# An attention block, then two layers of FFN, mixer and FFN

A Trainium2 kernel in Tile, and a series of changes to it. Each change is traced through the code, then its result is given.

The kernel runs `block1`, then for each of two layers an FFN, a mixer and a second FFN over 512 tokens kept as four tiles of 128. Activations and weights are split into a high and a low part, and `mm3` forms each such product from three matmuls that accumulate in a PSUM bank. In `mixer` the residual goes to `xd` in DRAM, `heads` and `scan` are generators that `weave` steps in turn, and `later` with `flush` delays work such as `turned`, which writes scan results into chunks 2 to 5 of `xTh` and `xTl`. `ac` projects chunks 0, 1, 6 and 7, adds the residual and stores the sum in `yd`, which is reloaded into `xr` before the last projection, `lnorm` and the transposes for the next stage. Tile's dependency tracking and the slots of each tag order the engines.

## The inputs

The reference program's inputs, by name, type and shape:

~~~text
x: float32 [1, 512, 1024]
norm_gain: float32 [1, 1024]
w_in: float32 [1, 1024, 8448]
q_norm_a: float32 [1, 64]
k_norm_a: float32 [1, 64]
q_norm_b: float32 [1, 64]
k_norm_b: float32 [1, 64]
sink_a: float32 [1, 8]
rel_bias: float32 [32, 32]
w_branch_a: float32 [1, 512, 1024]
w_branch_b: float32 [1, 512, 1024]
b_merge: float32 [1, 2, 1024]
w_out: float32 [1, 1024, 1024]
ffn1_w1_2: float32 [2, 1024, 2816]
ffn1_w3_2: float32 [2, 1024, 2816]
ffn1_w2_2: float32 [2, 2816, 1024]
ln1_g_2: float32 [2, 1024]
ln1_b_2: float32 [2, 1024]
w_in_2: float32 [2, 1024, 3360]
sgu_ln_g_2: float32 [2, 256]
sgu_ln_b_2: float32 [2, 256]
sgu_w_2: float32 [2, 4, 128, 128]
sgu_b_2: float32 [2, 4, 128]
gdn_conv_w_2: float32 [2, 4, 1536]
gdn_a_log_2: float32 [2, 8]
gdn_dt_bias_2: float32 [2, 8]
gdn_norm_g_2: float32 [2, 64]
gla_gate_up_2: float32 [2, 16, 128]
gla_gate_b_2: float32 [2, 128]
gla_norm_g_2: float32 [2, 64]
w_out_2: float32 [2, 1024, 1024]
ln2_g_2: float32 [2, 1024]
ln2_b_2: float32 [2, 1024]
ffn2_w1_2: float32 [2, 1024, 2816]
ffn2_w3_2: float32 [2, 1024, 2816]
ffn2_w2_2: float32 [2, 2816, 1024]
ln3_g_2: float32 [2, 1024]
ln3_b_2: float32 [2, 1024]
~~~

## The kernel

This version passes the check below. Parts that the changes do not touch are left out, as marked.

~~~python
import math
from contextlib import ExitStack
import numpy as np
import concourse.bass as bass
import concourse.tile as tile
from concourse import mybir
from concourse.masks import make_identity
from concourse._compat import with_exitstack
F32 = mybir.dt.float32
F32R = mybir.dt.float32r
BF16 = mybir.dt.bfloat16
I32 = mybir.dt.int32
AF = mybir.ActivationFunctionType
ALU = mybir.AluOpType
AX = mybir.AxisListType
PSUM = bass.MemoryType.PSUM
DRAM = bass.MemoryType.DRAM
T = 512
D = 1024
NT = 4
NEG = -1e30
ALPHA = (2.0 * 2) ** 0.25
BIAS_SPECS = (
# ... lines 24 to 28 left out
def _t5_bucket(rel):
    half, max_exact = 16, 8
    ret = (rel > 0).astype(np.int64) * half
    n = np.abs(rel)
    nf = np.maximum(n, max_exact).astype(np.float32)
    large = max_exact + (np.log(nf / np.float32(max_exact)) / np.float32(math.log(1024 / max_exact))
                         * np.float32(half - max_exact)).astype(np.int32)
    large = np.minimum(large, half - 1)
    return ret + np.where(n < max_exact, n, large)
def _onehot():
    oh = np.zeros((64, 4, 512), np.float32)
    for g, (w, off, stride, lim, mult) in enumerate(BIAS_SPECS):
        for i in range(w + 127):
            rel = (w - 1 - i) + off
            if abs(rel) <= lim and rel % mult == 0:
                oh[int(_t5_bucket(np.array(rel * stride))), g, i] = 1.0
            else:
                oh[32, g, i] = 1.0
    return oh
def _pairsel():
    e = np.zeros((128, 4, 128), np.float32)
    for p in range(4):
        for j in range(2):
            e[2 * p + j, p, j * 64:(j + 1) * 64] = 1.0
    return e
# ... lines 54 to 70 left out
def _blockdiag():
    return (np.arange(128)[:, None] // 32 == np.arange(256)[None, :] // 64).astype(np.float32)
def _gather():
    g = np.zeros((128, 15, 128), np.float32)
    for m in range(15):
        for j in range(128):
            g[16 * (j // 16) + m, m, j] = 1.0
    return g
CONSTS = {"c_onehot": _onehot(), "c_pairsel": _pairsel(), "c_masks": _masks(), "c_blockdiag": _blockdiag(),
          "c_gather": _gather()}
def build(ctx, tc, A, out, stage="all"):
    nc = tc.nc
    V, S, G, PE = nc.vector, nc.scalar, nc.gpsimd, nc.tensor
    const = ctx.enter_context(tc.tile_pool(name="const", bufs=1))
    xpool = ctx.enter_context(tc.tile_pool(name="xT", bufs=1))
    ident = const.tile([128, 128], F32, name="ident")
    make_identity(nc, ident)
    mhalf = const.tile([128, 1], F32, name="mhalf")
    nwt = const.tile([128, 4, 2, 16], F32, name="nwt")
    G.memset(mhalf, -0.5)
    xTh = xpool.tile([128, 8, T], F32R, name="xTh")
    xTl = xpool.tile([128, 8, T], F32R, name="xTl")
    uid = [0]
    def weights(es, nst, nw, side="left"):
        return pool(es, nm("w"), side), nst, nw
    def nm(s):
        uid[0] += 1
        return f"{s}{uid[0]}"
    def pool(es, name, side="left"):
        return es.enter_context(tc.tile_pool(name=name, bufs=1, side=side, reuse_waits="tile"))
    def mm(o, a, b, start=True, stop=True):
        PE.matmul(o, a, b, start=start, stop=stop)
    B = {}
    def banks(es, **n):
        B.clear()
        for name, bufs in n.items():
            B[name] = es.enter_context(tc.tile_pool(name=nm("ps" + name), bufs=bufs, space=PSUM, reuse_waits="tile"))
    def bank(name):
        return B[name].tile([128, 512], F32, tag="bank", name=nm(name))
    def mmbank():
        return bank("mm")
    def mxbank():
        return bank("mx")
    def bcast(t, n, total_shape=None):
        return t.unsqueeze(len(t.shape)).to_broadcast(list(t.shape) + [n])
    def rows(src):
        n = src.shape[-1]
        return bass.AP(tensor=src.tensor, offset=src.offset, ap=[[0, 128], [1, n]])
    def powhalf(o, i, mul, add):
        n = o.shape[-1]
        if n == 1:
            G.tensor_scalar(out=o, in0=i, scalar1=mul, scalar2=add, op0=ALU.mult, op1=ALU.add)
            G.tensor_tensor(out=o, in0=o, in1=mhalf, op=ALU.pow)
            return
        uid[0] += 1
        x, t = (nwt[:, uid[0] % 4, j, 0:n] for j in range(2))
        V.tensor_scalar(out=x, in0=i, scalar1=mul, scalar2=add, op0=ALU.mult, op1=ALU.add)
        V.tensor_scalar(out=o.bitcast(I32), in0=x.bitcast(I32), scalar1=-0.5, scalar2=1597463007.0, op0=ALU.mult, op1=ALU.add)
        for _ in range(3):
            V.tensor_mul(t, o, o)
            V.scalar_tensor_tensor(out=t, in0=t, scalar=-0.5, in1=x, op0=ALU.mult, op1=ALU.mult)
            V.scalar_tensor_tensor(out=o, in0=t, scalar=1.5, in1=o, op0=ALU.add, op1=ALU.mult)
    def split(hi, lo, src, eng=None):
        S.activation(hi, src, AF.Copy)
        V.tensor_sub(lo, src, hi.bitcast(F32))
    class Piece:
        def __init__(self, src, k0, nk, c0, ncol, w=None):
            wp, nst, nw = w or WP
            self.hk = nk // 2
            self.parts = []
            for h in range(2):
                r = (k0 + h * self.hk) * 128
                st = wp.tile([128, self.hk, ncol], F32, tag="wst", name=nm("wst"), bufs=nst)
                nc.sync.dma_start(st, src[r:r + self.hk * 128, c0:c0 + ncol].rearrange("(k p) c -> p k c", p=128))
                hi = wp.tile([128, self.hk, ncol], F32R, tag="wh", name=nm("wh"), bufs=nw)
                lo = wp.tile([128, self.hk, ncol], F32R, tag="wl", name=nm("wl"), bufs=nw)
                split(hi, lo, st)
                self.parts.append((hi, lo))
        def at(self, k):
            hi, lo = self.parts[k // self.hk]
            return hi[:, k % self.hk, :], lo[:, k % self.hk, :]
    WP = weights(ctx, 2, 4)
    later = []
    def flush():
        todo = later[:]
        later.clear()
        for f in todo:
            f()
    def mm3(o, ah, al, bh, bl, start, stop):
        mm(o, al, bh, start, False)
        mm(o, ah, bl, False, False)
        mm(o, ah, bh, False, stop)
    def ws_block(src, c0, nm_, sink, nk=8, xh=None, xl=None):
        xh = xTh if xh is None else xh
        xl = xTl if xl is None else xl
        for m in range(0, nm_, 2):
            g = min(2, nm_ - m)
            pc = Piece(src, 0, nk, c0 + m * 128, g * 128)
            ps = [mmbank() for _ in range(g)]
            for kh in range(0, nk, pc.hk):
                for j in range(g):
                    for k in range(kh, kh + pc.hk):
                        wh, wl = pc.at(k)
                        mm3(ps[j], wh[:, j * 128:(j + 1) * 128], wl[:, j * 128:(j + 1) * 128],
                            xh[:, k, :], xl[:, k, :], k == 0, k == nk - 1)
            flush()
            for j in range(g):
                sink(m + j, ps[j])
    def as_pieces(src, c0, ncol, nk=8):
        per = 4 if ncol > 256 else 8
        return [Piece(src, k1, min(per, nk - k1), c0, ncol) for k1 in range(0, nk, per)]
    def as_block(src, c0, ncol, sink, tok, nk=8, xh=None, xl=None, pcs=None):
        xh = xTh if xh is None else xh
        xl = xTl if xl is None else xl
# ... lines 185 to 197 left out
    def nat(t):
        return slice(t * 128, (t + 1) * 128)
    def perm(t):
        return slice(t, T, 4)
    def to_T(src, t):
        for h in range(2):
            half_T(src, t, h)
    def half_T(src, t, h):
        ps = mxbank()
        for j in range(4):
            PE.transpose(ps[:, j * 128:(j + 1) * 128], src[:, (4 * h + j) * 128:(4 * h + j + 1) * 128], ident)
        pv = ps.rearrange("p (k c) -> p k c", k=4)
        split(xTh[:, 4 * h:4 * h + 4, nat(t)], xTl[:, 4 * h:4 * h + 4, nat(t)], pv)
    def open_xr(side):
        A["xres"] = ExitStack()
        A["xr"] = pool(A["xres"], nm("xr"), side).tile([128, NT, D], F32, name=nm("xr"))
    def block1(ahead):
# ... lines 215 to 219 left out
        dp = ctx.enter_context(tc.tile_pool(name="b1d", bufs=1, space=DRAM))
        with tc.tile_pool(name="b1n", bufs=4, side="right", reuse_waits="tile") as np_:
            gb = np_.tile([128, D], F32, tag="gb", name="gb", bufs=1)
            nc.scalar.dma_start(gb, rows(A["norm_gain"][0]))
            for t in range(NT):
                xt = np_.tile([128, D], F32, tag="xt", name=nm("xt"))
                nc.sync.dma_start(xt, A["x"][0, nat(t), :])
                hn = np_.tile([128, D], F32, tag="hn", name=nm("hn"))
                ss = np_.tile([128, 1], F32, tag="ss", name=nm("ss"))
                S.activation(hn, xt, AF.Square, accum_out=ss)
                rs = np_.tile([128, 1], F32, tag="rs", name=nm("rs"))
# ... lines 231 to 237 left out
        for br in "ab":
            g = op.tile([128, 2], F32, name=f"gqk{br}")
# ... lines 240 to 242 left out
            o = op.tile([128, 1], F32, name=f"gq{br}")
# ... lines 244 to 246 left out
        sinkb = op.tile([128, 8], F32, name="sinkb")
        nc.sync.dma_start(sinkb, rows(A["sink_a"][0]))
        scr = dp.tile([4, 8, 512], F32, name="scr")
        with tc.tile_pool(name="b1b", bufs=1, side="right", reuse_waits="tile") as bp:
            oh = bp.tile([64, 4, 512], F32, name="oh")
            nc.scalar.dma_start(oh, A["c_onehot"])
            rb = bp.tile([64, 32], F32, name="rb")
            V.memset(rb[32:64], NEG)
            nc.scalar.dma_start(rb[0:32], A["rel_bias"])
            for g in range(4):
                ps = mxbank()
                mm(ps[0:8, :], rb[:, 8 * g:8 * g + 8], oh[:, g, :])
                vt = bp.tile([8, 512], F32, tag="vt", name=nm("vt"), bufs=2)
                S.activation(vt, ps[0:8, :], AF.Copy)
                nc.scalar.dma_start(scr[g], vt)
        psel = op.tile([128, 4, 128], F32R, name="psel")
        with tc.tile_pool(name="b1e", bufs=1, side="right", reuse_waits="tile") as ep:
            e32 = ep.tile([128, 4, 128], F32, name="e32")
            nc.scalar.dma_start(e32, A["c_pairsel"])
            S.activation(psel, e32, AF.Copy)
        oT = [op.tile([128, 4, T], F32, name=f"oT{g}") for g in range(4)]
        mst = [op.tile([128, 4, 8], F32, name=f"mst{g}") for g in range(4)]
        dst = [op.tile([128, 4, 8], F32, name=f"dst{g}") for g in range(4)]
        es1 = ExitStack()
        ap = pool(es1, "b1a")
        kbd = ap.tile([128, 4, 2, T], F32, name="kbd")
# ... lines 273 to 275 left out
        qT = ap.tile([128, 4, T], F32, name="qT")
        def headnorm(ps, nh, outs=None):
            w = nh * 64
            qn = ap.tile([128, 512], F32, tag="qn", name=nm("qn"), bufs=4)
            S.activation(qn[:, 0:w], ps, AF.Copy)
            sq = ap.tile([128, 512], F32, tag="sq", name=nm("sq"), bufs=1)
            S.activation(sq[:, 0:w], qn[:, 0:w], AF.Square)
            ss = ap.tile([128, 8], F32, tag="ss", name=nm("ss"), bufs=3)
            V.tensor_reduce(out=ss[:, 0:nh], in_=sq[:, 0:w].rearrange("p (h d) -> p h d", h=nh), axis=AX.X, op=ALU.add)
            rs = ap.tile([128, 8], F32, tag="rs", name=nm("rs"), bufs=3)
# ... lines 286 to 290 left out
        def group(g):
# ... lines 292 to 298 left out
            bias = ap.tile([128, 8, W], F32, tag="bias", name=nm("bias"), bufs=1)
            nc.scalar.dma_start(bias, bass.AP(tensor=scr.tensor, offset=scr.offset + g * 8 * 512,
                                              ap=[[1, 128], [512, 8], [1, W]]))
            def put_q(t, ps):
                qn = headnorm(ps, 8)
                def post():
                    tp = mxbank()
                    for p in range(4):
                        PE.transpose(tp[:, p * 128:(p + 1) * 128], qn[:, p * 128:(p + 1) * 128], ident)
                    S.activation(qT[:, :, nat(t)], tp.rearrange("a (p c) -> a p c", p=4), AF.Copy, scale=gq[br])
                later.append(post)
            v = {}
            def put_k(t, ps):
                qn = headnorm(ps, 8)
                def post():
                    tp = mxbank()
                    for p in range(4):
                        PE.transpose(tp[:, p * 128:(p + 1) * 128], qn[:, p * 128:(p + 1) * 128], ident)
                    tv = tp.rearrange("a (p c) -> a p c", p=4)
                    S.activation(kbd[0:64, :, 0, nat(t)], tv[0:64], AF.Copy)
                    V.tensor_copy(kbd[64:128, :, 1, nat(t)], tv[64:128])
                later.append(post)
            def put_v(t, ps):
                v[t] = ap.tile([128, 512], F32, tag="v", name=nm("v"), bufs=7)
                S.activation(v[t][:, 0:ps.shape[-1]], ps, AF.Copy)
            def put_kva(t, ps):
                kd = ap.tile([128, 2, 2, 64], F32, tag="kd", name=nm("kd"), bufs=2)
                headnorm(ps[:, 0:128], 2, [kd[:, :, j, :] for j in range(2)])
                def post():
                    tp = mxbank()
                    for k in range(2):
                        PE.transpose(tp[:, k * 128:(k + 1) * 128], kd[:, k].rearrange("p j d -> p (j d)"), ident)
                    tv = tp[:, 0:256].rearrange("a (p c) -> a p c", p=2)
                    S.activation(kbd[0:64, 0:2, 0, nat(t)], tv[0:64], AF.Copy)
                    V.tensor_copy(kbd[64:128, 0:2, 1, nat(t)], tv[64:128])
                later.append(post)
                put_v(t, ps[:, 128:256])
# ... lines 336 to 342 left out
            if g == 1:
                vsh = []
                for s in range(5):
                    vs = ap.tile([128, 512], F32, tag="v", name=nm("vsh"), bufs=7)
# ... lines 347 to 356 left out
            def span(t):
                if g >= 2:
                    return 0, 128, t * 128
                k0 = t * 128 + off
                return max(0, -k0), min(W, T - k0), k0
            nmx, es, ets, oacc = {}, {}, {}, {}
            def scores(t, p):
                lo, hi, k0 = span(t)
                w = hi - lo
                if p == 0:
                    nmx[t] = ap.tile([128, 8], F32, tag="nmx", name=nm("nmx"), bufs=3)
                e = es[t, p] = ap.tile([128, 2, W], F32, tag="e", name=nm("e"), bufs=4)
# ... lines 369 to 396 left out
            def chunks(t):
                lo, hi, _ = span(t)
                return (lo // 128, -(-hi // 128)) if g == 0 else (0, nchunk)
            def turn(t, p):
# ... lines 401 to 403 left out
                eTs = ets[t, p] = ap.tile([128, 2, 3, 128], F32, tag="eT", name=nm("eT"), bufs=3)
# ... lines 405 to 441 left out
        m1, d1 = (op.tile([128, 4, 8], F32, name=n) for n in ("m1", "d1"))
        for g in range(4):
            group(g)
            if g == 1:
                md = dp.tile([2, T, 8], F32, name="md")
# ... lines 447 to 450 left out
        for br, c0 in (("a", 5376), ("b", 5888)):
            gates[br] = op.tile([128, 4, T], F32, name=f"gate{br}")
            def put_gate(p, ps, br=br):
                S.activation(gates[br][:, p, :], ps, AF.Copy)
# ... lines 455 to 461 left out
        def headrows(src, g):
            ps = mxbank()
            for t in range(NT):
                PE.transpose(ps[0:8, nat(t)], src[:, t, :], ident)
            ch = cp.tile([128, T], F32R, name=f"ch{g}")
            cl = cp.tile([128, T], F32R, name=f"cl{g}")
            G.memset(ch.bitcast(F32), 0.0)
            G.memset(cl.bitcast(F32), 0.0)
            split(ch[0:8], cl[0:8], ps[0:8, :])
            chl[g] = (ch, cl)
        ea = cp.tile([128, 4, 8], F32, name="ea")
# ... lines 473 to 478 left out
        mx = cp.tile([128, 4, 8], F32, name="mxall")
        V.tensor_max(mx, mg_[1], mg_[2])
        V.tensor_max(mx, mx, mg_[3])
        den = cp.tile([128, 4, 8], F32, name="den")
# ... lines 483 to 492 left out
        bm = yp.tile([128, 16], F32, name="bm")
# ... lines 494 to 496 left out
        for br in "ab":
            yh[br] = yp.tile([128, 4, T], F32R, name=f"yh{br}")
            yl[br] = yp.tile([128, 4, T], F32R, name=f"yl{br}")
            gt = gates[br].rearrange("p k c -> p (k c)")
            S.activation(gt, gt, AF.Silu)
        def gate(br, groups):
            for p in range(4):
                y = cp.tile([128, T], F32, tag="y", name=nm("y"), bufs=3)
                for i, g in enumerate(groups):
# ... lines 506 to 510 left out
                    else:
                        o = y if i == 0 else cp.tile([128, T], F32, tag="y2", name=nm("y2"), bufs=3)
# ... lines 513 to 525 left out
        mh = mp.tile([128, 8, T], F32R, name="mh")
        ml = mp.tile([128, 8, T], F32R, name="ml")
        sgm = {}
        def merge_gates(mg):
            for b in range(2):
                def sink(m, ps, b=b):
                    i = b * 8 + mg + m
                    s = sgm[i] = yp.tile([128, T], F32, tag="sgm", name=nm("sgm"), bufs=8)
                    S.activation(s, ps, AF.Sigmoid, bias=bm[:, i:i + 1])
                ws_block(w_in, 6400 + b * 1024 + mg * 128, 2, sink)
        def merge(mg):
            def sink_a(m, ps):
                V.tensor_mul(sgm[mg + m], sgm[mg + m], ps)
            def sink_b(m, ps):
                a, b = sgm[mg + m], sgm[8 + mg + m]
                V.tensor_mul(b, b, ps)
                G.tensor_tensor(out=a, in0=a, in1=b, op=ALU.add)
                split(mh[:, mg + m, :], ml[:, mg + m, :], a)
            ws_block(A["w_branch_a"][0], mg * 128, 2, sink_a, nk=4, xh=yh["a"], xl=yl["a"])
            ws_block(A["w_branch_b"][0], mg * 128, 2, sink_b, nk=4, xh=yh["b"], xl=yl["b"])
# ... lines 546 to 555 left out
        for h in range(2):
            def sink(t, ps, h=h):
                xs = xr[:, t, h * 512:(h + 1) * 512]
                V.tensor_add(xs, xs, ps)
                def post():
                    half_T(xr[:, t, :], t, h)
                    S.activation(xs, xs, AF.Copy, scale=2 * ALPHA)
                later.append(post)
# ... lines 564 to 568 left out
    def lnorm(t, po, scale, g, b, pl, done):
        xs = A["xr"][:, t, :]
        st = pl.tile([128, 4], F32, tag="lnst", name=nm("lnst"), bufs=2)
        s0, s1, nmu, rs = (st[:, i:i + 1] for i in range(4))
        hs = [slice(h * 512, (h + 1) * 512) for h in range(2)]
        for h in range(2):
            V.tensor_tensor_reduce(out=xs[:, hs[h]], in0=po(h), in1=xs[:, hs[h]], scale=scale, scalar=0.0 if h == 0 else s0,
                                   op0=ALU.add, op1=ALU.add, accum_out=s0 if h == 0 else s1)
        V.tensor_scalar(out=nmu, in0=s1, scalar1=-1.0 / D, scalar2=None, op0=ALU.mult)
        xn = pl.tile([128, D], F32, tag="lnx", name=nm("lnx"), bufs=1)
        sq = pl.tile([128, D], BF16, tag="lnq", name=nm("lnq"), bufs=1)
        S.activation(sq, xs, AF.Square, bias=nmu, accum_out=rs)
        powhalf(rs, rs, 1.0 / D, 1e-5)
        V.scalar_tensor_tensor(out=xn, in0=xs, scalar=nmu, in1=g, op0=ALU.add, op1=ALU.mult)
        for h in range(2):
            V.scalar_tensor_tensor(out=xs[:, hs[h]], in0=xn[:, hs[h]], scalar=rs, in1=b[:, hs[h]], op0=ALU.mult, op1=ALU.add)
            if done:
                done(t, h)
    def put_out(t, h):
        hc = slice(h * 512, (h + 1) * 512)
        nc.sync.dma_start(out[0, nat(t), hc], A["xr"][:, t, hc])
    def ln_rows(pl, names, l):
        o = []
        for n in names:
            r = pl.tile([128, D], F32, name=nm("lnr"))
            nc.scalar.dma_start(r, rows(A[n][l]))
            o.append(r)
        return o
    def next_tile(t, scale):
        to_T(A["xr"][:, t, :], t)
        S.activation(A["xr"][:, t, :], A["xr"][:, t, :], AF.Copy, scale=scale)
    def open_ffn(l, f, pre=None):
        es, w = pre[0:2] if pre else (ExitStack(), None)
        w = w or weights(es, 3, 5, "right")
        return es, w, [Piece(A[f"{f}_{n}_2"][l], 0, 8, 0, 256, wp) for n, wp in (("w1", w), ("w3", WP if pre else w))], []
    def hidden_tiles(pl, bufs):
        return tuple(pl.tile([128, 2, T], F32R, tag=n, name=nm(n), bufs=bufs) for n in ("hh", "hl"))
    def prod(o, pc, j, n0, n1):
        for k in range(8):
            wh, wl = pc.at(k)
            mm3(o, wh[:, j * 128:(j + 1) * 128], wl[:, j * 128:(j + 1) * 128], xTh[:, k, n0:n1],
                xTl[:, k, n0:n1], k == 0, k == 7)
    def act(sa, pa, pb, oh, ol):
        S.activation(sa, pa, AF.Silu)
        V.tensor_mul(sa, sa, pb)
        split(oh, ol, sa)
    def hidden_half(pl, pre, n0, bufs):
        if not pre[3]:
            pre[3].extend(hidden_tiles(pl, bufs))
        hh, hl = pre[3]
        ab = [mmbank().rearrange("p (j n) -> p j n", j=2) for _ in range(2)]
        for i in range(2):
            for j in range(2):
                prod(ab[i][:, j, :], pre[2][i], j, n0, n0 + 256)
        sa = pl.tile([128, T], F32, tag="sa", name=nm("sa"), bufs=min(bufs, 2)).rearrange("p (j n) -> p j n", j=2)
        act(sa, ab[0], ab[1], hh[:, :, n0:n0 + 256], hl[:, :, n0:n0 + 256])
    def ffn(l, f, ln, pre, ahead=None, scale=None):
# ... lines 626 to 633 left out
        def hidden(c):
# ... lines 635 to 640 left out
            for j in range(2):
# ... lines 642 to 644 left out
                act(fp.tile([128, T], F32, tag="sa", name=nm("sa"), bufs=2), ab[0], ab[1], hh[:, j, :], hl[:, j, :])
            return hh, hl
        for cs in ((0,), (1, 2), (3, 4), (5, 6), (7, 8), (9, 10)):
            hs = [hidden(c) for c in cs]
            p2 = [Piece(w2, 2 * c, 2, 0, 1024, wf if c == 10 else WP) for c in cs]
            if 10 in cs and ahead:
                nxt = ahead(pre)
            nk = 2 * len(cs)
            for t in range(NT):
                pos = []
                for h in range(2):
                    po = mxbank()
                    for k in range(nk):
                        hh, hl = hs[k // 2]
                        wh, wl = p2[k // 2].at(k % 2)
                        mm3(po, hh[:, k % 2, nat(t)], hl[:, k % 2, nat(t)], wh[:, h * 512:(h + 1) * 512],
                            wl[:, h * 512:(h + 1) * 512], k == 0, k == nk - 1)
                    pos.append(po)
                    if 10 not in cs:
                        xs = xr[:, t, h * 512:(h + 1) * 512]
                        V.tensor_add(xs, xs, po)
                if 10 in cs:
                    if t > 0 and ahead:
                        next_tile(t - 1, scale)
                    lnorm(t, lambda h: pos[h], 0.5, g, b, fp, None if ahead else put_out)
        if ahead:
            next_tile(3, scale)
        esf.close()
        if not nxt or nxt[0] is not es:
            es.close()
        return nxt
    def hview(ap_, h):
        return ap_.rearrange("p (h d) -> p h d", h=h)
    def mixer(l, pre, ahead=None, scale=None):
        w = A["w_in_2"][l]
        esw = ExitStack()
        banks(esw, mm=3, gd=3, fl=2)
        B["mx"] = B["fl"]
        es0 = ExitStack()
        dp = es0.enter_context(tc.tile_pool(name=nm("mixd"), bufs=1, space=DRAM))
        od = dp.tile([T, 2, 256], F32, name=nm("od"))
        xd = dp.tile([T, D], F32, name=nm("xd"))
        yd = dp.tile([T, D], F32, name=nm("yd"))
        for t in range(NT):
            nc.scalar.dma_start(xd[nat(t), :], A["xr"][:, t, :])
        A["xres"].close()
        M = pool(es0, nm("mix"))
        mk = M.tile([128, 2, 128], F32, name=nm("mk"))
# ... lines 693 to 695 left out
        def gates_(n):
            return M.tile([128, NT, 8], F32, name=nm(n))
        beta, lg, eg, ekd, beg, gts, egq, ekl, ekh = (gates_(n) for n in ("beta", "lg", "eg", "ekd", "beg", "gts", "egq", "ekl", "ekh"))
        ekd2 = (ekl, ekh)
        esc = ExitStack()
        C = pool(esc, nm("mixc"), "right")
        es1 = ExitStack()
        P1 = pool(es1, nm("mixa"))
        mk1 = P1.tile([128, 4, 128], F32, name=nm("mk"))
        nc.scalar.dma_start(mk1, A["c_masks"][:, 0:4])
        tri, ch0, ch1, triu = (mk1[:, i] for i in range(4))
        def flat(a):
            return a.rearrange("p t c -> p (t c)")
        def softplus_neg(o, z):
            V.scalar_tensor_tensor(out=o, in0=z, scalar=-1.0, in1=z, op0=ALU.mult, op1=ALU.min)
            S.activation(o, o, AF.Exp)
            S.activation(o, o, AF.Ln, bias=1.0)
        msc = P1.tile([128, NT, 800], F32, name=nm("msc"))
        def put0(t, ps):
            S.activation(msc[:, t, 0:512], ps, AF.Copy)
        def put1(t, ps):
            S.activation(msc[:, t, 512:800], ps, AF.Copy)
        as_block(w, 2560, 512, put0, nat, pcs=pre)
        as_block(w, 3072, 288, put1, nat)
        dtb = P1.tile([128, 2, 8], F32, name=nm("dtb"))
# ... lines 721 to 726 left out
        zd = P1.tile([128, NT, 8], F32, name=nm("zd"))
# ... lines 728 to 749 left out
        gup = P1.tile([16, 128], F32, name=nm("gup"))
        nc.scalar.dma_start(gup, A["gla_gate_up_2"][l])
        gbr = P1.tile([128, 128], F32, name=nm("gbr"))
        nc.scalar.dma_start(gbr, rows(A["gla_gate_b_2"][l]))
        gng = P1.tile([128, 64], F32, name=nm("gng"))
        nc.scalar.dma_start(gng, rows(A["gla_norm_g_2"][l]))
        bd = P1.tile([128, 256], F32, name=nm("bd"))
        nc.scalar.dma_start(bd, A["c_blockdiag"])
        qb = P1.tile([128, NT, 4, 128], F32, name=nm("qb"))
# ... lines 759 to 761 left out
        def g1(n, *shape):
            return P1.tile([128, *shape], F32, name=nm("gl" + n))
        def g2(n, *shape, bufs=2):
            return P1.tile([128, *shape], F32, tag=f"gl{n}", name=nm("gl" + n), bufs=bufs)
# ... lines 766 to 768 left out
        glT = P1.tile([16, T], F32, name=nm("glT"))
# ... lines 770 to 848 left out
        ws = P1.tile([128, 4, 128], F32, name=nm("ws"))
# ... lines 850 to 855 left out
        sb4 = P1.tile([4, 128], F32, name=nm("sb4"))
# ... lines 857 to 859 left out
        sbT = P1.tile([128, 4], F32, name=nm("sbT"))
        S.activation(sbT, ps[:, 0:4], AF.Copy)
        lgr = P1.tile([128, 2, 256], F32, name=nm("lgr"))
        nc.scalar.dma_start(lgr[:, 0, :], rows(A["sgu_ln_g_2"][l]))
        nc.scalar.dma_start(lgr[:, 1, :], rows(A["sgu_ln_b_2"][l]))
        aa = P1.tile([128, NT, 512], F32, name=nm("aa"))
        def put_a(t, ps):
            S.activation(aa[:, t], ps, AF.Copy)
# ... lines 868 to 870 left out
        mv = P1.tile([128, NT, 2], F32, name=nm("amv"))
        rs = P1.tile([128, NT], F32, name=nm("ars"))
# ... lines 873 to 888 left out
        cw48 = C.tile([48, 128], F32, name=nm("cw48"))
# ... lines 890 to 892 left out
        cw = C.tile([128, 4, 12], F32, name=nm("cw"))
        S.activation(cw.rearrange("p k c -> p (k c)"), ps[:, 0:48], AF.Copy)
        gng2 = M.tile([128, 1], F32, name=nm("gng2"))
# ... lines 896 to 898 left out
        def put_qkv(kind, p, ps):
            if kind == 3:
                if p % 2 == 0:
                    zs[p // 2] = (M if p else C).tile([128, 2, T], F32, name=nm("zs"))
                S.activation(zs[p // 2][:, p % 2], ps, AF.Silu)
                return
            c = kind * 4 + p
            y = C.tile([128, T], F32, tag="cy", name=nm("cy"), bufs=3)
            S.activation(y, ps, AF.Copy, scale=cw[:, 3, c:c + 1])
            for k in (2, 1, 0):
                d = 3 - k
                V.scalar_tensor_tensor(out=y[:, d:T], in0=ps[:, 0:T - d], scalar=cw[:, k, c:c + 1], in1=y[:, d:T],
                                       op0=ALU.mult, op1=ALU.add)
            S.activation(y, y, AF.Silu)
            def post():
                tp = bank("fl")
                for t in range(NT):
                    PE.transpose(tp[:, nat(t)], y[:, nat(t)], ident)
                tv = tp.rearrange("a (t j d) -> a t j d", t=NT, j=2)
                if kind == 2:
                    vk[p] = C.tile([128, NT, 2, 2, 64], F32, tag="vk", name=nm("vk"), bufs=3)
                    V.tensor_tensor(out=vk[p][:, :, :, 0, :], in0=tv,
                                    in1=beta[:, :, 2 * p:2 * p + 2].unsqueeze(3).to_broadcast([128, NT, 2, 64]), op=ALU.mult)
                    return
                o = C.tile([128, NT, 2, 64], F32, tag="tk", name=nm("tk"), bufs=4)
                S.activation(o, tv, AF.Square)
                ss = C.tile([128, 8], F32, tag="css", name=nm("css"), bufs=2)
                V.tensor_reduce(out=ss, in_=o.rearrange("a t j d -> a (t j) d"), axis=AX.X, op=ALU.add)
                powhalf(ss, ss, 1.0, 1e-6)
                V.tensor_tensor(out=o, in0=tv, in1=ss.rearrange("a (t j) -> a t j", j=2).unsqueeze(3).to_broadcast([128, NT, 2, 64]),
                                op=ALU.mult)
                (qtok if kind == 0 else ktok)[p] = o
            later.append(post)
        es3 = ExitStack()
        P3 = pool(es3, nm("mixs"))
        es2 = ExitStack()
        P2 = pool(es2, nm("mixb"))
        gth = P2.tile([128, 15, 128], F32, name=nm("gth"))
        nc.scalar.dma_start(gth, A["c_gather"])
        mvz = P2.tile([128, NT, 2, 2, 2, 64], F32, name=nm("mvz"))
        for t in range(NT):
            G.memset(mvz[:, t], 0.0)
        ms32s = [P2.tile([128, 8, 128], F32, name=nm("ms32")) for _ in range(2)]
        y32s = [P2.tile([128, 8, 128], F32, name=nm("y32")) for _ in range(2)]
        ssts = [[P3.tile([128, 128], F32, name=nm("sst")) for _ in range(2)] for _ in range(2)]
        us = [P3.tile([128, NT, 128], F32, name=nm("u")) for _ in range(2)]
        for i in range(2):
            for a in (ms32s[i], y32s[i], *ssts[i]):
                G.memset(a, 0.0)
        def t2(n):
            return P2.tile([128, NT, 2, 64], F32, tag="t2", name=nm(n), bufs=5)
        def sm(n, wd):
            return P2.tile([128, 8, wd], F32, tag=f"sm{wd}", name=nm(n), bufs=6)
        def t3(n, tag, shape, bufs=2):
            return P3.tile(shape, F32, tag=tag, name=nm(n), bufs=bufs)
        def units(a):
            return a.rearrange("p t j d -> p (t j d)")
        wT, qT, ub, kd, PT = {}, {}, {}, {}, {}
        def heads(p):
            hs = slice(2 * p, 2 * p + 2)
            k, q, ms32, y32 = ktok[p], qtok[p], ms32s[p % 2], y32s[p % 2]
            wT[p], qT[p] = t3("wT", "wT", [128, T]), t3("qT", "qT", [128, T])
            ub[p], kd[p] = t3("ub", "ub", [128, NT, 2, 64]), t3("kd", "kd", [128, NT, 2, 2, 64])
            c64 = [128, NT, 2, 64]
            def perhead(a):
                return a[:, :, hs].unsqueeze(3).to_broadcast(c64)
            def overhead(a):
                return a.unsqueeze(1).unsqueeze(1).to_broadcast(c64)
            lgm = t2("lgm")
            E = PT[p] = t3("PT", "PT", [128, NT, 2, 64], 4)
            V.tensor_tensor(out=lgm, in0=overhead(mle), in1=perhead(lg), op=ALU.mult)
            ps = bank("gd")
            mm(ps, suf, units(lgm))
            S.activation(units(E), ps, AF.Exp)
            yield 1
            bk = t2("bk")
            V.tensor_tensor(out=bk, in0=k, in1=perhead(beta), op=ALU.mult)
# ... lines 976 to 1063 left out
            vs = P2.tile([128, 8, 2, 64], F32, tag="vs", name=nm("vs"), bufs=2)
            fs = vks.rearrange("a t j w d -> a (t j) w d")
            wk = t2("wk")
            for lhs, rhs, o in ((y32, fs, vs), (ms32, vs, fs), (y32, fs, None)):
                for hh in range(2):
# ... lines 1069 to 1075 left out
                    else:
                        pw = pv.rearrange("a (u w d) -> a u w d", u=4, w=2)
                        for wi, dst_ in ((1, wk), (0, ub[p])):
                            V.tensor_tensor(out=dst_[:, 2 * hh:2 * hh + 2].rearrange("a t j d -> a (t j) d"),
                                            in0=vs[:, h4, wi, :], in1=pw[:, :, wi, :], op=ALU.subtract)
                    yield 1
            for src, dst_ in ((wk, wT[p]), (q, qT[p])):
                tp = bank("gd")
                for t in range(NT):
                    PE.transpose(tp[:, nat(t)], src[:, t].rearrange("a j d -> a (j d)"), ident)
                S.activation(dst_, tp, AF.Copy)
                yield 1
        pos = {}
        def scan(p):
            sst, u = ssts[p % 2], us[p % 2]
            for t in range(NT):
                G.memset(u[64:128, t], 0.0)
            for n in range(8):
                t, a = n // 2, n % 2
                if n % 4 == 0 and p % 2 == 0:
                    pos[p // 2, n // 4] = bank("fl")
                po = pos[p // 2, n // 4]
                c0 = (p % 2) * 256 + (t % 2) * 128
                first, last = p % 2 == 0 and n % 4 < 2, p % 2 == 1 and n % 4 > 1
                r = slice(64 * a, 64 * a + 64)
                tk = slice(64 * n, 64 * n + 64)
                so, sn = sst[n % 2], sst[(n + 1) % 2]
                ps = bank("gd")
                ubt = ub[p][r, t].rearrange("a j d -> a (j d)")
                if n == 0:
                    V.tensor_copy(u[r, t], ubt)
                else:
                    mm(ps[r, 0:128], wT[p][:, tk], so)
                    V.tensor_tensor(out=u[r, t], in0=ubt, in1=ps[r, 0:128], op=ALU.subtract)
                    mm(po[r, c0:c0 + 128], qT[p][:, tk], so, first, False)
                yield 1
                if n < 7:
                    mm(ps[:, 128:256], kd[p][:, t, a].rearrange("a j d -> a (j d)"), u[:, t])
                    for j in range(2):
                        q = slice(64 * j, 64 * j + 64)
                        pq = ps[q, 128 + 64 * j:192 + 64 * j]
                        if n > 0:
                            V.scalar_tensor_tensor(out=sn[q, q], in0=so[q, q], scalar=gtv[q, t, a, p:p + 1], in1=pq,
                                                   op0=ALU.mult, op1=ALU.add)
                        else:
                            V.tensor_copy(sn[q, q], pq)
                for j in range(2):
                    c = slice(64 * j, 64 * j + 64)
                    mm(po[r, c0 + 64 * j:c0 + 64 * j + 64], PT[p][r, t, j, :], u[r, t, c], first and n == 0 and j == 0, last and j == 1)
                yield 1
                if n % 4 == 3 and p % 2 == 1:
                    outputs(p // 2, t // 2)
        def outputs(b, h):
            po = pos[b, h]
            o = t3("o", "o", [128, 4, 2, 64], 1)
            S.activation(units(o), po, AF.Square)
            ss = t3("oss", "oss", [128, 8])
            V.tensor_reduce(out=ss, in_=o.rearrange("a t j d -> a (t j) d"), axis=AX.X, op=ALU.add)
            powhalf(ss, ss, 1.0 / 64, 1e-5)
            def scaled():
                V.tensor_tensor(out=o.rearrange("a t j d -> a (t j) d"), in0=po.rearrange("a (u d) -> a u d", d=64),
                                in1=bcast(ss, 64), op=ALU.mult)
                later.append(turned)
            def turned():
                tp = bank("fl")
                for i in range(4):
                    PE.transpose(tp[:, nat(i)], o[:, i].rearrange("a j d -> a (j d)"), ident)
                hc = slice(h * 256, h * 256 + 256)
                z = zs[b][:, :, hc]
                V.scalar_tensor_tensor(out=z, in0=tp.rearrange("a (w c) -> a w c", w=2), scalar=gng2, in1=z,
                                       op0=ALU.mult, op1=ALU.mult)
                ks = slice(2 + 2 * b, 4 + 2 * b)
                split(xTh[:, ks, hc], xTl[:, ks, hc], z)
            later.append(scaled)
        def weave(*gens, fill=None, every=1):
            gens, n = list(gens), 0
            while gens:
                for g_ in list(gens):
                    if next(g_, 0) == 0:
                        gens.remove(g_)
                n += 1
                if fill is not None and n % every == 0:
                    next(fill, 0)
                if n % 3 == 2:
                    flush()
            for _ in fill or ():
                pass
            flush()
        def qkvz(kinds, m0, m1):
            for kind in kinds:
                ws_block(w, (512, 1024, 1536, 2048)[kind] + m0 * 128, m1 - m0,
                         lambda m, ps, kind=kind: put_qkv(kind, m0 + m, ps))
        wo = A["w_out_2"][l]
        def wout(ks, pcs, t, h, name="mm"):
            po = bank(name)
            hc = slice(h * 512, (h + 1) * 512)
            for k in ks:
                wh, wl = pcs[k - k % 2].at(k % 2)
                mm3(po, xTh[:, k, nat(t)], xTl[:, k, nat(t)], wh[:, hc], wl[:, hc], k == ks[0], k == ks[-1])
            return po
        def pieces(ks):
            return {k: Piece(wo, k, 2, 0, 1024) for k in ks[::2]}
        def ac():
            for t in range(NT):
                oa = C.tile([128, 4, 128], F32, tag="cy", name=nm("oa"), bufs=3)
                nc.scalar.dma_start(oa.rearrange("p k c -> p (k c)"), od[nat(t)].rearrange("t a c -> t (a c)"))
                ps = mmbank()
                for i in range(4):
                    PE.transpose(ps[:, i * 128:(i + 1) * 128], oa[:, i], ident)
                pv = ps.rearrange("p (k c) -> p k c", k=4)
                for i, k in ((0, 0), (2, 6)):
                    split(xTh[:, k:k + 2, nat(t)], xTl[:, k:k + 2, nat(t)], pv[:, i:i + 2])
                yield 1
            ks = (0, 1, 6, 7)
            pcs = pieces(ks)
            for t in range(NT):
                for h in range(2):
                    po = wout(ks, pcs, t, h)
                    hc = slice(h * 512, (h + 1) * 512)
                    ya = C.tile([128, 512], F32, tag="cy", name=nm("ya"), bufs=3)
                    nc.scalar.dma_start(ya, xd[nat(t), hc])
                    V.tensor_add(ya, ya, po)
                    nc.scalar.dma_start(yd[nat(t), hc], ya)
                    yield 1
        qkvz((1, 0, 2), 0, 2)
        weave(heads(0), heads(1))
        qkvz((1, 0, 2), 2, 4)
        def fills():
            for p in (0, 2):
                qkvz((3,), p, p + 2)
                yield 1
            yield from ac()
        weave(heads(2), heads(3), scan(0), scan(1), fill=fills(), every=2)
        es2.close()
        esc.close()
        open_xr("right")
        xr = A["xr"]
        es4 = ExitStack()
        P4 = pool(es4, nm("mixo"))
        for t in range(NT):
            nc.scalar.dma_start(xr[:, t, :], yd[nat(t), :])
        pcs = pieces((2, 3))
        weave(scan(2), scan(3))
        flush()
        g, b = ln_rows(P4, ("ln2_g_2", "ln2_b_2"), l)
        pcs.update(pieces((4, 5)))
        nxt = ahead() if ahead else None
        B["mx"] = B["mm"]
        for t in range(NT):
            po = [wout((2, 3, 4, 5), pcs, t, h, "mm" if t < 2 else "fl" if t + h == 4 else "gd") for h in range(2)]
            if t in (1, 2) and ahead:
                next_tile(t - 1, scale)
            lnorm(t, lambda h: po[h], 1.0, g, b, P4, None if ahead else put_out)
        if ahead:
            hidden_half(pool(nxt[0], nm("hid"), "right"), nxt, 0, 1)
            B["mx"] = B["gd"]
            next_tile(2, scale)
            next_tile(3, scale)
        es4.close()
        es3.close()
        es0.close()
        esw.close()
        return nxt
    A = dict(A)
    order = [(f"{n}{l}", l) for l in range(2) for n in "fmg"]
# ... lines 1241 to 1243 left out
    def opener(i):
        return lambda *a: opens[order[i][0][0]](order[i][1], *a)
    pre = block1(opener(0))
    for i, (name, l) in enumerate(order):
# ... lines 1248 to 1250 left out
        pre = runs[name[0]](l, pre, opener(i + 1), ALPHA if order[i + 1][0][0] == "m" else 2 * ALPHA)
    A["xres"].close()
@with_exitstack
def blocks_kernel(ctx: ExitStack, tc: tile.TileContext, args, out):
    build(ctx, tc, args, out)
_INS = ['x', 'norm_gain', 'w_in', 'q_norm_a', 'k_norm_a', 'q_norm_b', 'k_norm_b', 'sink_a', 'rel_bias', 'w_branch_a',
        'w_branch_b', 'b_merge', 'w_out', 'ffn1_w1_2', 'ffn1_w3_2', 'ffn1_w2_2', 'ln1_g_2', 'ln1_b_2', 'w_in_2',
        'sgu_ln_g_2', 'sgu_ln_b_2', 'sgu_w_2', 'sgu_b_2', 'gdn_conv_w_2', 'gdn_a_log_2', 'gdn_dt_bias_2',
        'gdn_norm_g_2', 'gla_gate_up_2', 'gla_gate_b_2', 'gla_norm_g_2', 'w_out_2', 'ln2_g_2', 'ln2_b_2',
        'ffn2_w1_2', 'ffn2_w3_2', 'ffn2_w2_2', 'ln3_g_2', 'ln3_b_2']
def kernel(**inputs):
    import concourse.bacc as bacc
    from concourse.bass_utils import run_bass_kernel_spmd
    nc = bacc.Bacc("TRN2", target_bir_lowering=False, num_devices=1)
    arrays, args = {}, {}
    for name in _INS + list(CONSTS):
        a = np.ascontiguousarray(CONSTS[name] if name in CONSTS else inputs[name])
        arrays[f"in_{name}_dram"] = a
        args[name] = nc.dram_tensor(f"in_{name}_dram", a.shape, mybir.dt.from_np(a.dtype), kind="ExternalInput").ap()
    out = nc.dram_tensor("out_0_dram", (1, T, D), F32, kind="ExternalOutput").ap()
# ... lines 1271 to 1275 left out
~~~

## The check

Each version is built for the chip and then run in the instruction-level simulator with its race detector on. The run must end, and the outputs must be finite and agree with the reference within bounds. A version can fail by a data race (a PSUM bank conflict among them), a semaphore race, a deadlock, NaN or inf, wrong values, a read of memory that it has not written, or a refusal by the build. The simulator fills memory that was never written with NaN and refuses most reads of bytes that still belong to an earlier tile. Tile gives a tile its slot at its first write; tiles of one tag take their slots in the order in which the code first writes them, while other ready work may be reordered; a deadlock over slots is found when the kernel is built.

## Change 1, to the kernel above

~~~diff
--- before.py
+++ after.py
@@ -9,7 +9,6 @@
 F32 = mybir.dt.float32
 F32R = mybir.dt.float32r
 BF16 = mybir.dt.bfloat16
-I32 = mybir.dt.int32
 AF = mybir.ActivationFunctionType
 ALU = mybir.AluOpType
 AX = mybir.AxisListType
@@ -85,8 +84,7 @@
     xpool = ctx.enter_context(tc.tile_pool(name="xT", bufs=1))
     ident = const.tile([128, 128], F32, name="ident")
     make_identity(nc, ident)
-    mhalf = const.tile([128, 1], F32, name="mhalf")
-    nwt = const.tile([128, 4, 2, 16], F32, name="nwt")
+    mhalf = const.tile([128, 64], F32, name="mhalf")
     G.memset(mhalf, -0.5)
     xTh = xpool.tile([128, 8, T], F32R, name="xTh")
     xTl = xpool.tile([128, 8, T], F32R, name="xTl")
@@ -118,18 +116,8 @@
         return bass.AP(tensor=src.tensor, offset=src.offset, ap=[[0, 128], [1, n]])
     def powhalf(o, i, mul, add):
         n = o.shape[-1]
-        if n == 1:
-            G.tensor_scalar(out=o, in0=i, scalar1=mul, scalar2=add, op0=ALU.mult, op1=ALU.add)
-            G.tensor_tensor(out=o, in0=o, in1=mhalf, op=ALU.pow)
-            return
-        uid[0] += 1
-        x, t = (nwt[:, uid[0] % 4, j, 0:n] for j in range(2))
-        V.tensor_scalar(out=x, in0=i, scalar1=mul, scalar2=add, op0=ALU.mult, op1=ALU.add)
-        V.tensor_scalar(out=o.bitcast(I32), in0=x.bitcast(I32), scalar1=-0.5, scalar2=1597463007.0, op0=ALU.mult, op1=ALU.add)
-        for _ in range(3):
-            V.tensor_mul(t, o, o)
-            V.scalar_tensor_tensor(out=t, in0=t, scalar=-0.5, in1=x, op0=ALU.mult, op1=ALU.mult)
-            V.scalar_tensor_tensor(out=o, in0=t, scalar=1.5, in1=o, op0=ALU.add, op1=ALU.mult)
+        G.tensor_scalar(out=o, in0=i, scalar1=mul, scalar2=add, op0=ALU.mult, op1=ALU.add)
+        G.tensor_tensor(out=o, in0=o, in1=mhalf[:, 0:n], op=ALU.pow)
     def split(hi, lo, src, eng=None):
         S.activation(hi, src, AF.Copy)
         V.tensor_sub(lo, src, hi.bitcast(F32))
@@ -1147,7 +1135,7 @@
                 ks = slice(2 + 2 * b, 4 + 2 * b)
                 split(xTh[:, ks, hc], xTl[:, ks, hc], z)
             later.append(scaled)
-        def weave(*gens, fill=None, every=1):
+        def weave(*gens, fill=None, every=1, start=0):
             gens, n = list(gens), 0
             while gens:
                 for g_ in list(gens):
@@ -1166,8 +1154,8 @@
                 ws_block(w, (512, 1024, 1536, 2048)[kind] + m0 * 128, m1 - m0,
                          lambda m, ps, kind=kind: put_qkv(kind, m0 + m, ps))
         wo = A["w_out_2"][l]
-        def wout(ks, pcs, t, h, name="mm"):
-            po = bank(name)
+        def wout(ks, pcs, t, h):
+            po = mmbank()
             hc = slice(h * 512, (h + 1) * 512)
             for k in ks:
                 wh, wl = pcs[k - k % 2].at(k % 2)
@@ -1191,21 +1179,15 @@
             for t in range(NT):
                 for h in range(2):
                     po = wout(ks, pcs, t, h)
-                    hc = slice(h * 512, (h + 1) * 512)
                     ya = C.tile([128, 512], F32, tag="cy", name=nm("ya"), bufs=3)
-                    nc.scalar.dma_start(ya, xd[nat(t), hc])
-                    V.tensor_add(ya, ya, po)
-                    nc.scalar.dma_start(yd[nat(t), hc], ya)
+                    S.activation(ya, po, AF.Copy)
+                    nc.scalar.dma_start(yd[nat(t), h * 512:(h + 1) * 512], ya)
                     yield 1
         qkvz((1, 0, 2), 0, 2)
         weave(heads(0), heads(1))
         qkvz((1, 0, 2), 2, 4)
-        def fills():
-            for p in (0, 2):
-                qkvz((3,), p, p + 2)
-                yield 1
-            yield from ac()
-        weave(heads(2), heads(3), scan(0), scan(1), fill=fills(), every=2)
+        qkvz((3,), 0, 4)
+        weave(heads(2), heads(3), scan(0), scan(1), fill=ac(), every=3)
         es2.close()
         esc.close()
         open_xr("right")
@@ -1215,21 +1197,29 @@
         for t in range(NT):
             nc.scalar.dma_start(xr[:, t, :], yd[nat(t), :])
         pcs = pieces((2, 3))
-        weave(scan(2), scan(3))
+        def pairs01():
+            for t in range(2, NT):
+                for h in range(2):
+                    po = wout((2, 3), pcs, t, h)
+                    xs = xr[:, t, h * 512:(h + 1) * 512]
+                    V.tensor_add(xs, xs, po)
+                    yield 1
+        weave(scan(2), scan(3), fill=pairs01(), every=3, start=4)
         flush()
         g, b = ln_rows(P4, ("ln2_g_2", "ln2_b_2"), l)
         pcs.update(pieces((4, 5)))
         nxt = ahead() if ahead else None
         B["mx"] = B["mm"]
         for t in range(NT):
-            po = [wout((2, 3, 4, 5), pcs, t, h, "mm" if t < 2 else "fl" if t + h == 4 else "gd") for h in range(2)]
-            if t in (1, 2) and ahead:
+            po = [wout((4, 5) if t >= 2 else (2, 3, 4, 5), pcs, t, h) for h in range(2)]
+            if t in (1, 3) and ahead:
                 next_tile(t - 1, scale)
             lnorm(t, lambda h: po[h], 1.0, g, b, P4, None if ahead else put_out)
+            if t == 1 and ahead:
+                next_tile(1, scale)
+                B["mx"] = B["fl"]
+                hidden_half(pool(nxt[0], nm("hid"), "right"), nxt, 0, 1)
         if ahead:
-            hidden_half(pool(nxt[0], nm("hid"), "right"), nxt, 0, 1)
-            B["mx"] = B["gd"]
-            next_tile(2, scale)
             next_tile(3, scale)
         es4.close()
         es3.close()
~~~

The change computes every `powhalf` on GpSimd with `ALU.pow`, has `ac` store only the copied `wout` product in `yd`, and moves part of the output projection into `pairs01` during the last scans. Two things are to be checked: whether `xr`, reloaded from `yd`, still receives the residual saved in `xd`, and whether `pairs01` reads `xTh` and `xTl` chunks 2 and 3 only after `turned` writes them.

At the top of `mixer`, `nc.scalar.dma_start(xd[nat(t), :], A["xr"][:, t, :])` saves the residual of all four tiles, and `A["xres"].close()` gives up its SBUF. The kernel brought it back in `ac`, which loaded `ya` from `xd[nat(t), hc]` and added `po`. The diff deletes that load and that add. `S.activation(ya, po, AF.Copy)` leaves only the product of chunks 0, 1, 6 and 7 in `ya`, and this goes to `yd`. `open_xr("right")` makes a new tile, first written by `nc.scalar.dma_start(xr[:, t, :], yd[nat(t), :])`. `pairs01` and `lnorm` then add products of chunks 2 to 5 only. The residual never reaches `xr`.

Chunks 2 and 3 are written by `turned` with `b` = 0. `scan(1)` makes its last `outputs` call in round 17, whose flush runs `scaled`; the weave's closing `flush()` leaves no `turned` behind. `pairs01` belongs to the next weave, so this place holds, although `start` is never tested.

`lnorm` thus normalises the branch sum without its skip path: finite values, but wrong ones.

Verdict: it gives wrong values.

Result: the version gave wrong values.

~~~text
output 0 (1, 512, 1024): relative error 1.255e+00 (under 2e-2 is asked for); farthest at (0, 338, 552): -3.972302198410034 for 3.314323663711548
~~~

## Change 2, to the kernel above

~~~diff
--- before.py
+++ after.py
@@ -9,7 +9,6 @@
 F32 = mybir.dt.float32
 F32R = mybir.dt.float32r
 BF16 = mybir.dt.bfloat16
-I32 = mybir.dt.int32
 AF = mybir.ActivationFunctionType
 ALU = mybir.AluOpType
 AX = mybir.AxisListType
@@ -85,8 +84,7 @@
     xpool = ctx.enter_context(tc.tile_pool(name="xT", bufs=1))
     ident = const.tile([128, 128], F32, name="ident")
     make_identity(nc, ident)
-    mhalf = const.tile([128, 1], F32, name="mhalf")
-    nwt = const.tile([128, 4, 2, 16], F32, name="nwt")
+    mhalf = const.tile([128, 64], F32, name="mhalf")
     G.memset(mhalf, -0.5)
     xTh = xpool.tile([128, 8, T], F32R, name="xTh")
     xTl = xpool.tile([128, 8, T], F32R, name="xTl")
@@ -118,18 +116,8 @@
         return bass.AP(tensor=src.tensor, offset=src.offset, ap=[[0, 128], [1, n]])
     def powhalf(o, i, mul, add):
         n = o.shape[-1]
-        if n == 1:
-            G.tensor_scalar(out=o, in0=i, scalar1=mul, scalar2=add, op0=ALU.mult, op1=ALU.add)
-            G.tensor_tensor(out=o, in0=o, in1=mhalf, op=ALU.pow)
-            return
-        uid[0] += 1
-        x, t = (nwt[:, uid[0] % 4, j, 0:n] for j in range(2))
-        V.tensor_scalar(out=x, in0=i, scalar1=mul, scalar2=add, op0=ALU.mult, op1=ALU.add)
-        V.tensor_scalar(out=o.bitcast(I32), in0=x.bitcast(I32), scalar1=-0.5, scalar2=1597463007.0, op0=ALU.mult, op1=ALU.add)
-        for _ in range(3):
-            V.tensor_mul(t, o, o)
-            V.scalar_tensor_tensor(out=t, in0=t, scalar=-0.5, in1=x, op0=ALU.mult, op1=ALU.mult)
-            V.scalar_tensor_tensor(out=o, in0=t, scalar=1.5, in1=o, op0=ALU.add, op1=ALU.mult)
+        G.tensor_scalar(out=o, in0=i, scalar1=mul, scalar2=add, op0=ALU.mult, op1=ALU.add)
+        G.tensor_tensor(out=o, in0=o, in1=mhalf[:, 0:n], op=ALU.pow)
     def split(hi, lo, src, eng=None):
         S.activation(hi, src, AF.Copy)
         V.tensor_sub(lo, src, hi.bitcast(F32))
@@ -1147,14 +1135,14 @@
                 ks = slice(2 + 2 * b, 4 + 2 * b)
                 split(xTh[:, ks, hc], xTl[:, ks, hc], z)
             later.append(scaled)
-        def weave(*gens, fill=None, every=1):
+        def weave(*gens, fill=None, every=1, start=0):
             gens, n = list(gens), 0
             while gens:
                 for g_ in list(gens):
                     if next(g_, 0) == 0:
                         gens.remove(g_)
                 n += 1
-                if fill is not None and n % every == 0:
+                if fill is not None and n > start and n % every == 0:
                     next(fill, 0)
                 if n % 3 == 2:
                     flush()
@@ -1200,12 +1188,8 @@
         qkvz((1, 0, 2), 0, 2)
         weave(heads(0), heads(1))
         qkvz((1, 0, 2), 2, 4)
-        def fills():
-            for p in (0, 2):
-                qkvz((3,), p, p + 2)
-                yield 1
-            yield from ac()
-        weave(heads(2), heads(3), scan(0), scan(1), fill=fills(), every=2)
+        qkvz((3,), 0, 4)
+        weave(heads(2), heads(3), scan(0), scan(1), fill=ac(), every=3)
         es2.close()
         esc.close()
         open_xr("right")
@@ -1215,21 +1199,29 @@
         for t in range(NT):
             nc.scalar.dma_start(xr[:, t, :], yd[nat(t), :])
         pcs = pieces((2, 3))
-        weave(scan(2), scan(3))
+        def pairs01():
+            for t in range(2, NT):
+                for h in range(2):
+                    po = wout((2, 3), pcs, t, h)
+                    xs = xr[:, t, h * 512:(h + 1) * 512]
+                    V.tensor_add(xs, xs, po)
+                    yield 1
+        weave(scan(2), scan(3), fill=pairs01(), every=3, start=4)
         flush()
         g, b = ln_rows(P4, ("ln2_g_2", "ln2_b_2"), l)
         pcs.update(pieces((4, 5)))
         nxt = ahead() if ahead else None
         B["mx"] = B["mm"]
         for t in range(NT):
-            po = [wout((2, 3, 4, 5), pcs, t, h, "mm" if t < 2 else "fl" if t + h == 4 else "gd") for h in range(2)]
-            if t in (1, 2) and ahead:
+            po = [wout((4, 5) if t >= 2 else (2, 3, 4, 5), pcs, t, h) for h in range(2)]
+            if t in (1, 3) and ahead:
                 next_tile(t - 1, scale)
             lnorm(t, lambda h: po[h], 1.0, g, b, P4, None if ahead else put_out)
+            if t == 1 and ahead:
+                next_tile(1, scale)
+                B["mx"] = B["fl"]
+                hidden_half(pool(nxt[0], nm("hid"), "right"), nxt, 0, 1)
         if ahead:
-            hidden_half(pool(nxt[0], nm("hid"), "right"), nxt, 0, 1)
-            B["mx"] = B["gd"]
-            next_tile(2, scale)
             next_tile(3, scale)
         es4.close()
         es3.close()
~~~

The change moves every `powhalf` to GpSimd, runs `qkvz((3,), 0, 4)` before the weave, adds the `pairs01` fill behind `start=4`, and calls `hidden_half` after tile 1. Two things are to be checked: whether `pairs01` reads `xTh` chunks 2 and 3 after `turned` writes them, and whether the three `mm` banks, shared by `wout`, `next_tile` and `hidden_half`, are always released in an order that lets each proceed.

`turned` with `b` = 0 writes chunks 2 and 3, and `scan(1)` queues it through `outputs(0, 0)` and `outputs(0, 1)`. `scan(1)` yields 16 times, so its last `outputs` comes in round 17. As 17 % 3 == 2, that round's flush runs `scaled`, which queues `turned`, and the weave's closing `flush()` leaves none pending. `pairs01` is the fill of the next weave, first stepped at n == 6. Its reads follow the writes in the code, and Tile tracks that dependency.

`pairs01` takes one `mm` bank per step, freed by `V.tensor_add(xs, xs, po)`. At t == 1, `po` holds two banks while the two halves of `next_tile(0)` pass through the third; `split` frees it, and the columns it overwrites were last read by `wout` at t == 0. `lnorm` frees `po`. `next_tile(1)` takes two, then `hidden_half` two, freed by `act`. After that `B["mx"]` is `fl`, so only `wout` uses `mm`, two banks per tile, freed by `lnorm`. No release waits for a bank requested later.

Verdict: it passes the check.

Result: the version passed the check.

## Change 3, on top of change 2

~~~diff
--- before.py
+++ after.py
@@ -1142,7 +1142,7 @@
                     if next(g_, 0) == 0:
                         gens.remove(g_)
                 n += 1
-                if fill is not None and n > start and n % every == 0:
+                if fill is not None and n % every == 0:
                     next(fill, 0)
                 if n % 3 == 2:
                     flush()
@@ -1213,7 +1213,7 @@
         nxt = ahead() if ahead else None
         B["mx"] = B["mm"]
         for t in range(NT):
-            po = [wout((4, 5) if t >= 2 else (2, 3, 4, 5), pcs, t, h) for h in range(2)]
+            po = [wout((4, 5) if t >= 2 else (2, 3, 4, 5), pcs, t, h, "mm" if t < 2 else "gd") for h in range(2)]
             if t in (1, 3) and ahead:
                 next_tile(t - 1, scale)
             lnorm(t, lambda h: po[h], 1.0, g, b, P4, None if ahead else put_out)
~~~

The change drops the `n > start` condition from `weave`, so `pairs01` may begin at the third round, and takes the last two token tiles' `wout` banks from `gd`. Two things are to be checked: whether `turned` has written chunks 2 and 3 of `xTh` and `xTl` before `pairs01` first reads them, and whether the `gd` slots are free of scan tiles when `wout` first writes them.

Chunks 2 and 3 belong to `b` = 0, so they come from `outputs(0, 0)` and `outputs(0, 1)`, which `scan(1)` calls in rounds 9 and 17 of the weave filled by `ac`. The flushes at n == 11 and n == 14 run `scaled` and `turned` for the first. For the second, n == 17 runs `scaled`, and the next flush, the weave's closing one if no other, runs `turned`. The weave of `scan(2)` and `scan(3)` starts after that. Its fill now steps at n == 3, 6, 9 and 12, and `wout((2, 3), pcs, t, h)` reads no chunk that this weave still writes, since `b` = 1 fills chunks 4 and 5.

`gd` has three banks. In `scan` every `ps` is read by `V` within its own step n, the last at n == 7 by the subtract into `u[r, t]`, and all of this precedes the projection loop in the code. `wout` then takes two `gd` banks for t == 2, which that tile's `lnorm` reads and frees before the code writes the two for t == 3. `next_tile` uses `fl` there and `hidden_half` uses `mm`, so nothing else draws on `gd`.

Verdict: it passes the check.

Result: the version passed the check.

## Change 4, on top of change 2

~~~diff
--- before.py
+++ after.py
@@ -928,10 +928,10 @@
             G.memset(mvz[:, t], 0.0)
         ms32s = [P2.tile([128, 8, 128], F32, name=nm("ms32")) for _ in range(2)]
         y32s = [P2.tile([128, 8, 128], F32, name=nm("y32")) for _ in range(2)]
-        ssts = [[P3.tile([128, 128], F32, name=nm("sst")) for _ in range(2)] for _ in range(2)]
+        ssts = [[P3.tile([128, 64], F32, name=nm("sst")) for _ in range(2)] for _ in range(2)]
         us = [P3.tile([128, NT, 128], F32, name=nm("u")) for _ in range(2)]
         for i in range(2):
-            for a in (ms32s[i], y32s[i], *ssts[i]):
+            for a in (ms32s[i], y32s[i]):
                 G.memset(a, 0.0)
         def t2(n):
             return P2.tile([128, NT, 2, 64], F32, tag="t2", name=nm(n), bufs=5)
@@ -1093,20 +1093,23 @@
                 if n == 0:
                     V.tensor_copy(u[r, t], ubt)
                 else:
-                    mm(ps[r, 0:128], wT[p][:, tk], so)
+                    for j in range(2):
+                        q = slice(64 * j, 64 * j + 64)
+                        mm(ps[r, q], wT[p][q, tk], so[q])
                     V.tensor_tensor(out=u[r, t], in0=ubt, in1=ps[r, 0:128], op=ALU.subtract)
-                    mm(po[r, c0:c0 + 128], qT[p][:, tk], so, first, False)
+                    for j in range(2):
+                        q = slice(64 * j, 64 * j + 64)
+                        mm(po[r, c0 + 64 * j:c0 + 64 * j + 64], qT[p][q, tk], so[q], first and j == 0, False)
                 yield 1
                 if n < 7:
-                    mm(ps[:, 128:256], kd[p][:, t, a].rearrange("a j d -> a (j d)"), u[:, t])
                     for j in range(2):
                         q = slice(64 * j, 64 * j + 64)
-                        pq = ps[q, 128 + 64 * j:192 + 64 * j]
-                        if n > 0:
-                            V.scalar_tensor_tensor(out=sn[q, q], in0=so[q, q], scalar=gtv[q, t, a, p:p + 1], in1=pq,
-                                                   op0=ALU.mult, op1=ALU.add)
-                        else:
-                            V.tensor_copy(sn[q, q], pq)
+                        mm(ps[q, 128:192], kd[p][:, t, a, j, :], u[:, t, q])
+                    if n > 0:
+                        V.scalar_tensor_tensor(out=sn, in0=so, scalar=gtv[:, t, a, p:p + 1], in1=ps[:, 128:192],
+                                               op0=ALU.mult, op1=ALU.add)
+                    else:
+                        V.tensor_copy(sn, ps[:, 128:192])
                 for j in range(2):
                     c = slice(64 * j, 64 * j + 64)
                     mm(po[r, c0 + 64 * j:c0 + 64 * j + 64], PT[p][r, t, j, :], u[r, t, c], first and n == 0 and j == 0, last and j == 1)
@@ -1213,7 +1216,7 @@
         nxt = ahead() if ahead else None
         B["mx"] = B["mm"]
         for t in range(NT):
-            po = [wout((4, 5) if t >= 2 else (2, 3, 4, 5), pcs, t, h) for h in range(2)]
+            po = [wout((4, 5) if t >= 2 else (2, 3, 4, 5), pcs, t, h, "mm" if t < 2 else "gd") for h in range(2)]
             if t in (1, 3) and ahead:
                 next_tile(t - 1, scale)
             lnorm(t, lambda h: po[h], 1.0, g, b, P4, None if ahead else put_out)
~~~

The change stores each scan state as a 64-column `sst` without a memset, splits the state matmuls per head, and takes late `wout` banks from `gd`. Two things are to be checked: whether the two heads' 64-row matmuls into `ps[r]` and `po[r]` neither collide nor disturb each other's sums under their start flags, and whether every `sst` element is written before it is read.

For n >= 1 the diff issues `mm(po[r, c0 + 64 * j:c0 + 64 * j + 64], qT[p][q, tk], so[q], first and j == 0, False)` for both heads. The stationary rows lie on partitions 0 to 63 for j == 0 and 64 to 127 for j == 1, so the two are different row tiles of the 64 by 64 mode. Both write 64 fp32 columns of one `fl` bank on the same partitions `r`. The flags are sound, since j == 1 never clears. But row tiles run concurrently, and no other engine's work stands between the two for PE to wait on. The Trainium skill's PSUM page says such writes to one bank and quadrant collide and that software must separate them. At `scan(0)`, n == 1, they do collide.

`mm(ps[r, q], wT[p][q, tk], so[q])` repeats the fault in a `gd` bank. That tile must first get one of three slots shared with `heads` and `scan(1)`, while `po` has held its bank since n == 0, so the `po` pair can issue first.

For `sst`, every step with n < 7 writes all of `sn` before it becomes `so`, so that place holds.

Verdict: it fails with a data race.

Result: the version failed with a data race.

~~~text
PsumBankConflict: PSUM bank conflict (core 0): PE WRITE(fl1681_9507) and the earlier PE WRITE(fl1681_9507) both use PSUM bank 6, partitions 64-95, and nothing orders them: the earlier instruction is PE instruction #5554 and engine PE is only synchronized with PE instructions through #5538. PSUM collision: two Tensor Engine matmuls from different row tiles (stationary operands at SBUF partitions 0 and 64, tiling mode 64x64) write the same PSUM bank quadrant (partitions 64-127 and 64-127) without ordering. The PE array runs different row tiles of one tiling mode concurrently; on trn2 this is NRT error 1004 (PSUM_COLLISION) at 4 or more fp32 columns per matmul and silently wrong sums at 1-2 columns. Order the two with a semaphore wait, or put them on different banks. (neuron-cc's scheduler fences such pairs, in a pass concourse does not run; Tile serializes the accesses to each PSUM bank.)
[cut]
~~~
